# A change to a kernel

A Trainium2 kernel in Tile for eight cores. Each change is traced through the code before it is run; then its result is given, and at the end why.

## The inputs

From the reference program:

~~~python
D_MODEL = 2048
BATCH = 1
SEQ = 256
DEPTH = 2
D_A = D_MODEL // 2
A_HEAD = 128
A_HEADS = D_A // A_HEAD
A_CHUNK = 128
D_B = D_MODEL // 2
B_GROUPS = 4
B_GROUP = D_B // B_GROUPS
B_WINDOWS = (2, 4, 8, 16)
D_C = D_MODEL
C_HEAD = 128
C_HEADS = D_C // C_HEAD
C_CHUNK = 64
D_FF = 5632
CONV_W = 3
N_EVEN = (DEPTH + 1) // 2
N_ODD = DEPTH // 2
ALPHA = (2 * DEPTH) ** 0.25
BETA = (8 * DEPTH) ** -0.25
LN_EPS = 1e-5
kernel_name = 'hybrid_gmlp_pool_hgrn2_convffn_deepnorm'
_first_inputs = setup_float32
_narrow_inputs = setup_float32
~~~

The reference program's inputs, by name, type and shape, before any split over the cores:

~~~text
x: bfloat16 [1, 256, 2048]
ev_w_in: bfloat16 [1, 2048, 3072]
ev_ln_v_g: bfloat16 [1, 1024]
ev_ln_v_b: bfloat16 [1, 1024]
ev_w_s: bfloat16 [1, 8, 128, 128]
ev_b_s: bfloat16 [1, 8, 128]
ev_w_pool: bfloat16 [1, 4, 256, 256]
ev_pool_scale: bfloat16 [1, 1024]
ev_w_out: bfloat16 [1, 2048, 2048]
od_w_in: bfloat16 [1, 2048, 8192]
od_norm_g: bfloat16 [1, 2048]
od_w_out: bfloat16 [1, 2048, 2048]
lb_param: bfloat16 [2, 2048]
ffn_w_up: bfloat16 [2, 2048, 11264]
ffn_conv_w: bfloat16 [2, 3, 11264]
ffn_conv_b: bfloat16 [2, 11264]
ffn_w_down: bfloat16 [2, 5632, 2048]
ln1_g: bfloat16 [2, 2048]
ln1_b: bfloat16 [2, 2048]
ln2_g: bfloat16 [2, 2048]
ln2_b: bfloat16 [2, 2048]
~~~

## The kernel

This version passes the check below. Parts that the changes do not touch are left out, as marked.

~~~python
import numpy as np
import ml_dtypes
import concourse.bass as bass
import concourse.tile as tile
import concourse.bass_isa as bass_isa
from concourse import mybir
from concourse.masks import make_identity
BF = mybir.dt.bfloat16
F32 = mybir.dt.float32
I32 = mybir.dt.int32
ALU = mybir.AluOpType
AF = mybir.ActivationFunctionType
AX = mybir.AxisListType
ET = mybir.EngineType
ALL = ("core_a", "core_b", "hbm")
T = 256
D = 2048
FF = 5632
FC = FF // 8
KT = D // 128
EPS = 1e-5
ALPHA = 4 ** 0.25
MAGIC = float(0x5F3759DF)
RB, RC, RS = 3.334403111768857, 4.997372851347683, 2.662969228817982
def input_shard_spec():
    return {
        "ev_w_out": (None, ALL, None),
        "od_norm_g": (None, ALL),
        "od_w_out": (None, ALL, None),
        "lb_param": (None, ALL),
        "ffn_w_down": (None, ALL, None),
    }
# ... lines 33 to 48 left out
def kernel(tc, ins, outs):
# ... lines 50 to 57 left out
    with es:
# ... lines 59 to 64 left out
        HT = range(2)
        xg = [act.tile([128, 8, 256], BF, name=f"xg{h}") for h in HT]
        recv = [act.tile([128, 8, 256], BF, name=f"recv{h}") for h in HT]
        send = [act.tile([128, 8, KT, 16], BF, name=f"send{h}") for h in HT]
        stg = act.tile([128, 8, 4], F32, name="stg")
        xres = [act.tile([128, KT, 16], F32, name=f"xres{h}") for h in HT]
# ... lines 71 to 77 left out
        queue = []
        last = {}
        def pump(n, after=None):
            for _ in range(n):
                if queue:
                    queue.pop(0)(after)
                    after = None
        def wdma(out_ap, in_ap, depth=2):
            queue.append(lambda after: wdma_now(out_ap, in_ap, depth, after))
        def wdma_now(out_ap, in_ap, depth=2, after=None):
            d = nc.sync.dma_start(out=out_ap, in_=in_ap)
            if after is not None:
                tc.add_manual_dep(d.ins, after.ins.name, sync, reason="an exchange first")
            if depth and len(chain) >= depth:
                tc.add_manual_dep(d.ins, chain[-depth].ins.name, sync, reason="few loads in flight")
            chain.append(d)
            for _ in range(1 if "up" in last else 2):
                if small:
                    small.pop(0)()
            return d
        ev = es.enter_context(ExitStack())
        evp = ev.enter_context(tc.sbuf_pool(name="evp", bufs=1))
        zb = cst.tile([128, 512], BF, name="zb")
        nc.vector.memset(zb[:], 0.0)
        def keep_warm(n):
            p = ps.tile([128, 512], F32, tag="out", bufs=2, name="p_warm")
            for _ in range(n):
                nc.tensor.matmul(p[:], zb[:, 0:128], zb[:], start=True, stop=True)
        keep_warm(8)
        warm = cst.tile([128, 1], F32, name="warm")
# ... lines 108 to 110 left out
        for h in HT:
            t = evp.tile([128, D], BF, name=f"xs{h}")
# ... lines 113 to 116 left out
        w2 = evp.tile([128, KT, 256], BF, name="w2")
        w1 = evp.tile([128, KT, 256], BF, name="w1")
        def ev_in(t, base, kq, n=8):
            return nc.sync.dma_start(
                out=t[:, n * kq:n * kq + n, :],
                in_=ins["ev_w_in"][0][128 * n * kq:128 * n * (kq + 1), bass.ds(base, 256)]
                .rearrange("(k p) c -> p k c", p=128))
        for kh in range(2):
            ev_in(w2, pid * 256 + 1024, kh)
        wsr = evp.tile([128, 2, 128], BF, name="wsr")
        band = evp.tile([128, 3, 128], BF, name="band")
        pscol = evp.tile([128, 2], BF, name="pscol")
        vgb = evp.tile([128, 2, 256], BF, name="vgb")
        rcnt = evp.tile([128, 19], F32, name="rcnt")
# ... lines 131 to 138 left out
        rows1 = evp.tile([128, 128], BF, name="rows1")
# ... lines 140 to 147 left out
        wpool = evp.tile([128, 2, 256], BF, name="wpool")
        nc.sync.dma_start(out=wpool[:], in_=ins["ev_w_pool"][0][bass.ds(p4, 1)]
                          .rearrange("o (k p) d -> p (o k) d", p=128))
        bsr = evp.tile([128, 256], BF, name="bsr")
        rone = evp.tile([128, 128], BF, name="rone")
# ... lines 153 to 156 left out
        rows2 = evp.tile([128, 128], BF, name="rows2")
        nc.vector.memset(rows2[:], 0.0)
        cw, cb = ins["ffn_conv_w"], ins["ffn_conv_b"]
        CWROW, CBROW = {}, {}
# ... lines 161 to 176 left out
        ngb = cst.tile([128, 256], BF, name="ngb")
        small.append(lambda: nc.sync.dma_start(out=ngb[:], in_=ins["od_norm_g"][:, :].broadcast_to([128, 256])))
        brow = cst.tile([128, 256], BF, name="brow")
# ... lines 180 to 182 left out
        ta = wgt.tile([128, KT, 768], BF, name="ta")
        tb = wgt.tile([128, KT, 640], BF, name="tb")
        wdn = wgt.tile([128, 6, D], BF, name="wdn")
# ... lines 186 to 198 left out
        def load_down(l):
            w = ins["ffn_w_down"][l]
            nq = 2 + 2 * l
            for q in range(nq):
                c = slice(D // nq * q, D // nq * (q + 1))
                wdma(wdn[:, 0:2, c], w[0:256, c].rearrange("(k p) c -> p k c", p=128), depth=3 + l)
                wdma(wdn[64:128, 5, c], w[256:320, c], depth=3 + l)
                wdma(wdn[:, 2:5, c], w[320:704, c].rearrange("(k p) c -> p k c", p=128), depth=3 + l)
        ident = cst.tile([128, 128], BF, name="ident")
        make_identity(nc, ident[:])
        upper = cst.tile([128, 128], BF, name="upper")
# ... lines 210 to 212 left out
        bmask = cst.tile([128, 128], BF, name="bmask")
        nc.vector.tensor_copy(out=bmask[:], in_=upper[:])
        nc.vector.memset(bmask[0:64, 64:128], 0.0)
        zeros = cst.tile([128, 64], F32, name="zeros")
        nc.vector.memset(zeros[:], 0.0)
        actT = [act.tile([128, 6, 128], BF, name=f"actT{h}") for h in HT]
        for h in HT:
            nc.gpsimd.memset(actT[h][0:64, 5, :], 0.0)
        hs = act.tile([128, 11, 2 + T], F32, name="hs")
        nc.vector.memset(hs[:, :, 0:2], 0.0)
        wpar = cst.tile([128, 1], F32, name="wpar")
# ... lines 224 to 226 left out
        def newton(x, tag):
            n = x.shape[-1]
            yi = tmp.tile([128, n], I32, name="nw_i" + tag)
# ... lines 230 to 233 left out
            t = tmp.tile([128, n], F32, name="nw_t" + tag)
# ... lines 235 to 238 left out
            q = tmp.tile([128, n], F32, name="nw_q" + tag)
            nc.vector.scalar_tensor_tensor(out=q[:], in0=t[:], scalar=-RB, in1=t[:], op0=ALU.add, op1=ALU.mult)
            yield
            z = tmp.tile([128, n], F32, name="nw_z" + tag)
            nc.vector.scalar_tensor_tensor(out=z[:], in0=q[:], scalar=RC, in1=y, op0=ALU.add, op1=ALU.mult)
            return z
        def drain(g):
            while True:
                try:
                    next(g)
                except StopIteration as e:
                    return e.value
        def steps(gen, n):
            for _ in range(n):
                next(gen, None)
        def drive(main, side, n):
            while True:
                try:
                    next(main)
                except StopIteration as e:
                    return e.value
                for _ in range(n):
                    next(side, None)
        def bc_t(col):
            return col.rearrange("p (c o) -> p c o", o=1).broadcast_to([128, KT, 16])
        def bc_c(row):
            return row.rearrange("p (o t) -> p o t", o=1).broadcast_to([128, KT, 16])
        def reduce_scatter(h):
            sem = next(sem_iter)
            n = cc.remote_dma_broadcast_einops(
                recv[h][:], send[h][:].rearrange("p s c t -> p s (c t)"), remote_sem=sem,
                rearrange="R p S f -> S p R f")
            cc.wait_inc(sem, n, acquire=[recv[h][:]])
        def layer_norm(h, gcol, bcol, pe, rows=False, stat=False, late=False):
            r = recv[h]
            s = tmp.tile([128, KT, 16], F32, name="ln_s", bufs=2)
            sf = s[:].rearrange("p c t -> p (c t)")
            xf = xres[h][:].rearrange("p c t -> p (c t)")
            if pe:
                part = ps.tile([128, 256], F32, tag="m", name="p_ln")
                n = 6 if stat else 8
                for k in range(n):
                    last["sum"] = nc.tensor.matmul(part[:], ident[:], r[:, k, :], start=(k == 0), stop=(k == n - 1))
                if stat:
                    for k in (6, 7):
# ... lines 284 to 286 left out
            else:
                t1 = tmp.tile([128, 4, 256], BF, name="ln_t1", bufs=1)
                nc.vector.tensor_tensor(out=t1[:], in0=r[:, 0:4, :], in1=r[:, 4:8, :], op=ALU.add)
                yield
                t2 = tmp.tile([128, 2, 256], F32, name="ln_t2", bufs=1)
# ... lines 292 to 299 left out
            sq = tmp.tile([128, KT, 16], F32, name="ln_sq", bufs=2)
            m2 = tmp.tile([128, 16], F32, name="ln_m2")
            st = tmp.tile([128, 32], F32, name="ln_st")
            ar = tmp.tile([128, 32], F32, name="ln_ar")
            if pe:
                nc.scalar.activation(sq[:], s[:], AF.Square)
            last["red"] = nc.vector.tensor_reduce(out=st[:, 0:16], in_=s[:].rearrange("p c t -> p t c"), axis=AX.X, op=ALU.add)
            nc.gpsimd.partition_all_reduce(ar[:, 0:16], st[:, 0:16], 128, bass_isa.ReduceOp.add)
            yield
# ... lines 309 to 314 left out
            mt = tmp.tile([128, 16], F32, name="ln_mv")
# ... lines 316 to 319 left out
            d = tmp.tile([128, KT, 16], F32, name="ln_d", bufs=2)
# ... lines 321 to 323 left out
            var = tmp.tile([128, 16], F32, name="ln_var")
# ... lines 325 to 342 left out
            if rows:
                xb = tmp.tile([128, 2, 16, 8], BF, name="ln_xr")
# ... lines 345 to 352 left out
            xb = tmp.tile([128, KT, 16], BF, name="ln_xb")
            last["xb", h] = nc.vector.tensor_tensor(out=xb[:], in0=d[:], in1=bc_t(bcol), op=ALU.add)
            yield
            return xb, d
        def all_gather(h, xb):
            sem = next(sem_iter)
            n = cc.remote_dma_broadcast_einops(
                xg[h][:], xb, remote_sem=sem, repeat="R p f -> S p R f")
            cc.wait_inc(sem, n, acquire=[xg[h][:]])
        def proj_out(h, lhs, rhs, nk, evac="av", late=(), early=3):
            tiles = {}
            units = ((0, 4), (4, 4), (8, 4), (12, 2), (14, 2))
            def mm(q, ks, first, last_):
                c0, n = units[q]
                if first:
                    if late and q == 3 and early > 3:
                        tiles[q] = ps.tile([128, 4, 128], F32, tag="up", name="p_out")
                    elif q == 2:
                        tiles[q] = ps.tile([128, 4, 128], F32, tag="m", name="p_out")
                    else:
                        tiles[q] = ps.tile([128, 4, 128], F32, tag="out", bufs=2, name="p_out")
# ... lines 374 to 383 left out
            for q, (c0, n) in enumerate(units):
# ... lines 385 to 390 left out
                if evac[q % len(evac)] == "a":
                    last["out", h] = nc.scalar.copy(out=dst, in_=src)
                else:
                    last["out", h] = nc.vector.tensor_copy(out=dst, in_=src)
                yield
            reduce_scatter(h)
        def post(which, l, h, alone=False, stat=False, late=False):
            xb, d = yield from layer_norm(h, ln_col(which, 0, l), ln_col(which, 1, l), alone, stat=stat, late=late)
            all_gather(h, xb[:].rearrange("p c t -> p (c t)"))
            yield
            last["ln", h] = nc.vector.tensor_tensor(out=xres[h][:], in0=d[:], in1=bc_t(ln_col(which, 1, l)), op=ALU.add)
        xT = [evp.tile([128, KT, 128], BF, name=f"xT{h}") for h in HT]
        for h in HT:
            for q in range(2):
                p = ps.tile([128, 8, 128], BF, tag="up", name="p_t")
# ... lines 406 to 412 left out
        vst = evp.tile([128, 2, 2], F32, name="vst")
        vg, xbs = [], []
        pv = [ps.tile([128, 256], F32, tag="m", name=f"p_v{h}") for h in HT]
# ... lines 416 to 419 left out
        g16 = evp.tile([128, 256], F32, name="g16")
        for h in HT:
            g = evp.tile([128, 256], F32, name=f"vg{h}")
            nc.scalar.activation(g[:], pv[h][:], AF.Gelu_apprx_tanh, accum_out=vst[:, h, 0:1])
            q = evp.tile([128, 256], F32, name="vsq")
            stat = nc.scalar.activation(q[:], g[:], AF.Square, accum_out=vst[:, h, 1:2])
            vg.append(g)
            t = evp.tile([128, 256], BF, name=f"xbs{h}")
            nc.vector.tensor_copy(out=t[:], in_=pv[h][:])
            xbs.append(t)
            if h == 0:
                nc.vector.tensor_scalar(out=g16[:], in0=vgb[:, 0, :], scalar1=role[:, 0:1], scalar2=32 / RS,
                                        op0=ALU.mult, op1=ALU.mult)
                psc = evp.tile([128, 2], F32, name="psc")
                nc.vector.tensor_scalar(out=psc[:], in0=pscol[:], scalar1=role[:, 1:2], scalar2=None, op0=ALU.mult)
                vb1 = evp.tile([128, 256], BF, name="vb1")
                nc.vector.tensor_scalar(out=vb1[:], in0=vgb[:, 1, :], scalar1=role[:, 0:1], scalar2=None, op0=ALU.mult)
            nc.vector.tensor_tensor(out=g[:], in0=g[:], in1=g16[:], op=ALU.mult)
        wout = evp.tile([128, 2, D], BF, name="wout")
# ... lines 439 to 442 left out
        xown = evp.tile([32, D], BF, name="xown")
# ... lines 444 to 448 left out
        pu = [ps.tile([128, 2, 128], F32, tag="m", name=f"p_u{h}") for h in HT]
        def u_part(kh, h, j):
            for k in range(8 * kh, 8 * kh + 8):
                nc.tensor.matmul(pu[h][:, j, :], w1[:, k, 128 * j:128 * j + 128], xT[h][:, k, :],
                                 start=(k == 0 and j == 0), stop=(k == KT - 1 and j == 1))
        u_part(0, 0, 0)
        u_part(0, 0, 1)
        wsT = evp.tile([128, 2, 128], BF, name="wsT")
        p = ps.tile([128, 2, 128], BF, tag="out", bufs=2, name="p_ws")
# ... lines 458 to 462 left out
        pT = [evp.tile([128, 2, 128], BF, name=f"pT{h}") for h in HT]
        for h in HT:
            p = ps.tile([128, 2, 128], F32, tag="up", name="p_pool")
# ... lines 466 to 480 left out
        ug = [evp.tile([128, 2, 128], F32, name=f"ug{h}") for h in HT]
        def u_gelu(h):
            g = ug[h]
            nc.scalar.activation(g[:], pu[h][:], AF.Gelu_apprx_tanh)
            nc.scalar.activation(g[:, 0, :], g[:, 0, :], AF.Identity, bias=psc[:, 0:1], scale=role[:, 0:1])
        def u_rest(h):
            g = ug[h]
            nc.vector.tensor_scalar(out=g[:, 1, :], in0=g[:, 1, :], scalar1=role[:, 0:1], scalar2=psc[:, 1:2],
                                    op0=ALU.mult, op1=ALU.add)
# ... lines 490 to 492 left out
        u_part(1, 0, 1)
        u_gelu(0)
        pg = [ps.tile([128, 2, 128], F32, tag="up", name=f"p_gate{h}") for h in HT]
        def pool_part(h):
            for i in range(2):
                for j in range(2):
                    nc.tensor.matmul(pg[h][:, i, :], wpool[:, j, 128 * i:128 * i + 128], pT[h][:, j, :],
                                     start=(i == 0 and j == 0), stop=False)
                nc.tensor.matmul(pg[h][:, i, :], rone[:], bsr[:, 128 * i:128 * i + 128], start=False, stop=False)
        pool_part(0)
        vs = evp.tile([128, 2, 2], F32, name="vs")
        nc.vector.tensor_reduce(out=vs[:].rearrange("p h s -> p (h s)"),
                                in_=stg[:, 0:4, :].rearrange("p r f -> p f r"), axis=AX.X, op=ALU.add)
        vvar = evp.tile([128, 2], F32, name="vvar")
        nc.vector.scalar_tensor_tensor(out=vvar[:], in0=vs[:, :, 0], scalar=1.0 / 1024, in1=vs[:, :, 0],
                                       op0=ALU.mult, op1=ALU.mult)
        nvm = evp.tile([128, 2], F32, name="nvm")
        nc.vector.tensor_scalar(out=nvm[:], in0=vs[:, :, 0], scalar1=-1.0 / 1024, scalar2=None, op0=ALU.mult)
        nc.vector.scalar_tensor_tensor(out=vvar[:], in0=vs[:, :, 1], scalar=1024 * EPS, in1=vvar[:],
                                       op0=ALU.add, op1=ALU.subtract)
        ng = newton(vvar[:], "v")
        def v_center(h):
            nc.vector.scalar_tensor_tensor(out=vg[h][:], in0=g16[:], scalar=nvm[:, h:h + 1], in1=vg[h][:],
                                           op0=ALU.mult, op1=ALU.add)
        next(ng)
        next(ng)
        v_center(0)
        vr = drain(ng)
        ys = []
        ys = [evp.tile([128, 2, 128], BF, name=f"y0{h}") for h in HT]
        def v_norm(h):
            vb = evp.tile([128, 256], BF, name=f"vnb{h}")
            nc.vector.scalar_tensor_tensor(out=vb[:], in0=vg[h][:], scalar=vr[:, h:h + 1], in1=vb1[:],
                                           op0=ALU.mult, op1=ALU.add)
            return vb
        def gate(h, vb):
            for j in range(2):
                nc.tensor.matmul(pg[h][:, j, :], vb[:, 128 * j:128 * j + 128], wsT[:, j, :], start=False, stop=(j == 1))
        def mix(h):
            nc.vector.tensor_tensor(out=ys[h][:], in0=pg[h][:], in1=ug[h][:], op=ALU.mult)
        def mix_out(h):
            return proj_out(h, lambda k, c: wout[:, k, 128 * c:128 * c + 128], lambda k: ys[h][:, k, :], 2,
                            "avava" if h else "vaaav")
        u_part(1, 1, 0)
        gate(0, v_norm(0))
        u_rest(0)
        mix(0)
        v_center(1)
        vnb1 = v_norm(1)
        u_part(1, 1, 1)
        u_gelu(1)
        mo = mix_out(0)
        steps(mo, 2)
        pool_part(1)
        gate(1, vnb1)
        u_rest(1)
        mix(1)
        drain(mo)
        p = ps.tile([128, KT, 32], BF, tag="m", name="p_own")
        for ct in range(KT):
            nc.tensor.transpose(p[:, ct, :], xown[:, 128 * ct:128 * ct + 128], ident[0:32, 0:32])
        for h in HT:
            nc.scalar.copy(out=xres[h][:], in_=p[:, :, 16 * h:16 * h + 16])
        drain(mix_out(1))
        lcols = cst.tile([128, 128], F32, name="lcols")
        p = ps.tile([128, 128], BF, tag="up", name="p_col")
        nc.tensor.transpose(p[:], rows1[:], ident[:])
        for b in range(2):
            nc.scalar.activation(lcols[:].rearrange("p (w b c) -> p w b c", w=2, b=2)[:, :, b, :],
                                 p[:].rearrange("p (w b c) -> p w b c", w=2, b=2)[:, :, b, :],
                                 AF.Copy, scale=1.0 if b else D ** 0.5 / RS)
        load_up(0)
        load_down(0)
        pump(3)
        last["up"] = True
        pump(1, last["out", 0])
        def conv_col(l, j, i, t):
            if i == 2:
                at = 80 + l * 3 + j if j < 3 else 86 + l
            else:
                at, nt = (CWROW if j < 3 else CBROW)[0 if t < 2 else 2]
                at += ((l * 3 + j if j < 3 else l) * 2 + i) * nt + (t if t < 2 else t - 2)
            return c2[:, at:at + 1]
        def ln_col(which, b, l):
            at = ((which - 1) * 2 + b) * 32 + l * 16
            return lcols[:, at:at + 16]
        c2 = cst.tile([128, 128], F32, name="c2")
        def param_cols():
            p = ps.tile([128, 128], BF, tag="up", name="p_col")
            nc.tensor.transpose(p[:], rows2[:], ident[:])
            nc.scalar.copy(out=c2[:], in_=p[:])
        def merge(a, b, na, nb):
            live = [a, b]
            while live:
                for g, n in ((a, na), (b, nb)):
                    for _ in range(n):
                        if g in live:
                            try:
                                next(g)
                            except StopIteration:
                                live.remove(g)
        pa, pb = post(1, 0, 0, True, True), post(1, 0, 1, True)
        steps(pa, 1)
        pump(4, last["sum"])
        while small:
            small.pop(0)()
        steps(pa, 10)
        nc.scalar.activation(warm[:], warm[:], AF.Silu)
        steps(pb, 1)
        steps(pa, 2)
        steps(pb, 1)
        pump(2, last["red"])
        drain(pb)
        drain(pa)
        pump(1, last["ln", 0])
        pump(100)
        keep_warm(10)
        param_cols()
        ev.close()
        odt = es.enter_context(tc.sbuf_pool(name="odt", bufs=1, reuse_waits="tile"))
        odp = es.enter_context(tc.sbuf_pool(name="odp", bufs=1, reuse_waits="tile"))
        def xrhs(h, k):
            return xg[h][:, :, 16 * k:16 * k + 16]
        def up_lhs(i, t):
            if i == 2:
                return lambda k: ta[:, k, 256:384]
            if (i == 0) == (t < 2):
                o = 128 * t if i == 0 else 384 + 128 * (t - 2)
                return lambda k: ta[:, k, o:o + 128]
            o = 128 * t if i == 1 else 256 + 128 * (t - 2)
            return lambda k: tb[:, k, o:o + 128]
        def up_conv(l, h, t, p, kinds, tail=None):
            o = 2 + 128 * h
            s0 = 2 * t if t < 5 else 10
            lo, n = min(i % 2 for i in kinds), len(kinds)
            nc.scalar.copy(out=hs[:, s0 + lo:s0 + lo + n, o:o + 128], in_=p[:, lo:lo + n, :])
            av = {}
            for i in kinds:
                av[i % 2] = tmp.tile([128, 128], F32, name=f"cv{i}", bufs=4)
                nc.scalar.activation(av[i % 2][:], p[:, i % 2, :], AF.Identity, bias=conv_col(l, 3, i, t),
                                     scale=conv_col(l, 2, i, t))
            for k, sh in ((1, 1), (0, 2)):
                for i in kinds:
                    a = av[i % 2]
                    nc.vector.scalar_tensor_tensor(out=a[:], in0=hs[:, s0 + i % 2, o - sh:o - sh + 128],
                                                   scalar=conv_col(l, k, i, t), in1=a[:], op0=ALU.mult, op1=ALU.add)
                if k and tail:
                    tail()
                if k and last.get("hook"):
                    last.pop("hook")()
            return av
        def ffn_up(l, h, pairs, split_at=()):
            tail = None
            for t in pairs:
                kinds = (0, 1) if t < 2 else (1, 0) if t < 5 else (2,)
                split = t in split_at or (t == pairs[-1] and t < 5)
                av = {}
                for part in ([(i,) for i in kinds] if split else [kinds]):
                    p = ps.tile([128, 2, 128], F32, tag="up", name="p_up")
                    for i in part:
                        w = up_lhs(i, t)
                        for k in range(KT):
                            nc.tensor.matmul(p[:, i % 2, :], w(k), xrhs(h, k), start=(k == 0), stop=(k == KT - 1))
                    yield
                    av.update(up_conv(l, h, t, p, part, tail))
                    tail = None
                    if part[-1] == kinds[-1]:
                        def tail(t=t, av=av, parts=(0, 1), keep={}):
                            if 0 in parts:
                                keep[t] = tmp.tile([128, 128], F32, name="sa")
                            sa = keep[t]
                            if t < 5:
                                if 0 in parts:
                                    nc.scalar.activation(sa[:], av[0][:], AF.Silu)
                                if 1 not in parts:
                                    return
                                nc.vector.tensor_tensor(out=actT[h][:, t, :], in0=sa[:], in1=av[1][:], op=ALU.mult)
                            else:
                                nc.scalar.activation(sa[64:128, :], av[0][0:64, :], AF.Silu)
                                nc.vector.tensor_tensor(out=actT[h][64:128, 5, :], in0=sa[64:128, :],
                                                        in1=av[0][64:128, :], op=ALU.mult)
                    yield
            if t < 5:
                tail(parts=(0,))
                yield
                tail(parts=(1,))
            else:
                tail()
        def ffn_down(l, h):
            return proj_out(h, lambda k, c: wdn[:, k, 128 * c:128 * c + 128], lambda k: actT[h][:, k, :], 6,
                            "avava" if (l, h) == (0, 0) else "aaava" if l and h else "a", late=(3, 4) if l or h else (4,), early=4 if l or h else 2)
        def adv(main, n, side=None, m=0):
            for _ in range(n):
                next(main, None)
                if side is not None:
                    steps(side, m)
        def ffn(l):
            drain(ffn_up(l, 1, (0, 1)))
            drain(ffn_up(l, 0, (5,)))
            drain(ffn_up(l, 1, (5,)))
            drain(ffn_up(l, 0, (2, 3, 4)))
            up = ffn_up(l, 1, (2, 3), (2,))
            adv(up, 2)
            drain(ffn_down(l, 0))
            pump(9, last["out", 0])
            side_a = post(2, l, 0, True, late=2)
            def ln_step():
                steps(side_a, 1)
            adv(up, 5)
            ln_step()
            adv(up, 2)
            ln_step()
            drain(up)
            ln_step()
            up = ffn_up(l, 1, (4,))
            adv(up, 1)
            ln_step()
            last["hook"] = ln_step
            adv(up, 1)
            steps(side_a, 2)
            adv(up, 1)
            ln_step()
            last["hook"] = ln_step
            adv(up, 1)
            ln_step()
            adv(up, 1)
            ln_step()
            drain(up)
            drive(ffn_down(l, 1), side_a, 3)
            drain(side_a)
            pump(3, last["ln", 0])
            pump(2, last["out", 1])
        wod = [odp.tile([128, KT, 256], BF, name=f"wod{i}") for i in range(2)]
        wig = odp.tile([128, KT, 2, 256], BF, name="wig")
        for i in (1, 0, 2, 3):
            for kh in range(4):
                dst = (wod[i][:, 4 * kh:4 * kh + 4, :] if i < 2 else wig[:, 4 * kh:4 * kh + 4, i - 2, :])
                wdma(dst, ins["od_w_in"][0][512 * kh:512 * kh + 512, bass.ds(pid * 256 + 2048 * i, 256)]
                     .rearrange("(k p) c -> p k c", p=128), depth=3)
        wodo = odp.tile([128, 2, D], BF, name="wodo")
        for k in range(2):
            for q in range(2):
                wdma(wodo[:, k, 1024 * q:1024 * q + 1024],
                     ins["od_w_out"][0][128 * k:128 * k + 128, 1024 * q:1024 * q + 1024], depth=3)
        pump(len(queue) - 14)
        drain(ffn_up(0, 0, (0, 1)))
        lbt = cst.tile([128, 2], F32, name="lbt")
        nc.vector.tensor_tensor(out=lbt[:], in0=c2[:, 88:90], in1=c2[:, 90:92], op=ALU.subtract)
        nc.scalar.activation(lbt[:], lbt[:], AF.Tanh, scale=0.5)
        lc1 = cst.tile([128, 2], F32, name="lc1")
        nc.vector.tensor_scalar(out=lc1[:], in0=lbt[:], scalar1=0.25, scalar2=0.25, op0=ALU.mult, op1=ALU.add)
        lc0 = cst.tile([128, 2], F32, name="lc0")
        nc.vector.tensor_scalar(out=lc0[:], in0=lc1[:], scalar1=-1.0, scalar2=1.0, op0=ALU.mult, op1=ALU.add)
        lcm = cst.tile([128, 2], F32, name="lcm")
        nc.vector.tensor_scalar(out=lcm[:], in0=lc1[:], scalar1=-1.0, scalar2=None, op0=ALU.mult)
        ngr = cst.tile([128, 256], F32, name="ngr")
        nc.vector.tensor_scalar(out=ngr[:], in0=ngb[:], scalar1=0.5 / RS, scalar2=None, op0=ALU.mult)
        ngh = cst.tile([128, 2], F32, name="ngh")
        nc.vector.tensor_scalar(out=ngh[:], in0=c2[:, 92:94], scalar1=0.5 / RS, scalar2=None, op0=ALU.mult)
        half = cst.tile([128, 2], F32, name="half")
        nc.vector.memset(half[:], 0.0)
        nc.vector.memset(half[0:64, 0:1], 1.0)
        nc.vector.memset(half[64:128, 1:2], 1.0)
        ffn(0)
        nc.sync.dma_start(out=brow[:], in_=brow_in)
        load_up(1)
        load_down(1)
        pump(16)
        Sw = [None]
        decay_to_end = [odp.tile([128, 2, 2, 64], F32, name=f"decay{h}") for h in HT]
        for h in HT:
            nc.gpsimd.memset(decay_to_end[h][:, :, :, 63:64], 1.0)
        qpad = [odp.tile([128, 2, 192], BF, name=f"qpad{h}") for h in HT]
        for h in HT:
            nc.gpsimd.memset(qpad[h][:, :, 64:128], 0.0)
        Sb = [[None, None], [None, None]]
        od = [{}, {}]
        def od_proj(h):
            pfq = [ps.tile([128, 2, 128], F32, tag="m", name=f"p_{n}") for n in "fq"]
            od[h]["p"] = pfq
            xc = odp.tile([128, KT, 128], BF, name="xc")
            nc.vector.tensor_copy(out=xc[:].rearrange("p c (r t) -> p c r t", r=8),
                                  in_=xg[h][:].rearrange("p r (c t) -> p c r t", t=16))
            for i in range(2):
                for hd in range(2):
                    for k in range(KT):
                        nc.tensor.matmul(pfq[i][:, hd, :], wod[1 - i][:, k, 128 * hd:128 * hd + 128],
                                         xrhs(h, k), start=(k == 0), stop=(k == KT - 1))
                    yield
            pi = ps.tile([128, 256], F32, tag="m", name="p_i")
            pg = ps.tile([128, 2, 128], F32, tag="m", name="p_g")
            od[h]["pig"] = pi, pg
            for k in range(KT):
                nc.tensor.matmul(pi[:], xc[:, k, :], wig[:, k, 0, :], start=(k == 0), stop=(k == KT - 1))
                if k % 8 == 7:
                    yield
            if h:
                for k in range(KT):
                    nc.tensor.matmul(pg[:].rearrange("p d e -> p (d e)"), xc[:, k, :], wig[:, k, 1, :],
                                     start=(k == 0), stop=(k == KT - 1))
                    if k % 4 == 3:
                        yield
                return
            for hd in range(2):
                for k in range(KT):
                    nc.tensor.matmul(pg[:, hd, :], wig[:, k, 1, 128 * hd:128 * hd + 128], xrhs(h, k),
                                     start=(k == 0), stop=(k == KT - 1))
                    if k % 4 == 3:
                        yield
        def od_elem(h):
            pf, pq = od[h]["p"]
            th = odt.tile([128, 2, 128], F32, name="od_th")
            qs = odt.tile([128, 2, 128], F32, name="od_qs")
            f = odt.tile([128, 2, 128], F32, name="od_f")
            kk = odt.tile([128, 2, 128], F32, name="od_k")
            F = odt.tile([128, 2, 2, 64], F32, name=f"od_F{h}")
            kd = odt.tile([128, 2, 128], BF, name=f"od_kd{h}")
            G = decay_to_end[h]
            f4 = f[:].rearrange("p d (n c) -> p d n c", c=64)
            rl = odt.tile([128, 2, 2], F32, name="od_rl")
            od[h].update(F=F, kd=kd)
            nc.scalar.activation(th[:], pf[:], AF.Tanh, scale=0.5)
            for hd in range(2):
                nc.scalar.activation(f[:, hd, :], th[:, hd, :], AF.Identity, bias=lc0[:, hd:hd + 1],
                                     scale=lc1[:, hd:hd + 1])
            yield
            for hd in range(2):
                for n in range(2):
                    nc.vector.tensor_tensor_scan(out=F[:, hd, n, :], data0=f4[:, hd, n, :],
                                                 data1=zeros[:], initial=1.0, op0=ALU.mult, op1=ALU.add)
                    if hd == 0 and n == 0:
                        for j in range(2):
                            nc.scalar.activation(kk[:, j, :], th[:, j, :], AF.Identity, bias=lc1[:, j:j + 1],
                                                 scale=lcm[:, j:j + 1])
                    yield
                    nc.vector.tensor_tensor_scan(out=G[:, hd, n, 62::-1], data0=f4[:, hd, n, 63:0:-1],
                                                 data1=zeros[:, 0:63], initial=1.0, op0=ALU.mult, op1=ALU.add)
                    yield
            nc.scalar.activation(qs[:], pq[:], AF.Silu)
            nc.vector.reciprocal(rl[:], F[:, :, :, 63])
            yield
            nc.vector.tensor_tensor(out=kd[:], in0=kk[:], in1=G[:].rearrange("p d n c -> p d (n c)"), op=ALU.mult)
            yield
            for hd in range(2):
                for n in range(2):
                    nc.vector.scalar_tensor_tensor(out=qpad[h][:, hd, 128 * n:128 * n + 64],
                                                   in0=qs[:, hd, 64 * n:64 * n + 64], scalar=rl[:, hd, n:n + 1],
                                                   in1=F[:, hd, n, :], op0=ALU.mult, op1=ALU.mult)
                    yield
        def od_val(h):
            vb = odt.tile([128, 2, 128], BF, name=f"od_vb{h}")
            nc.scalar.copy(out=vb[:].rearrange("p d e -> p (d e)"), in_=od[h]["pig"][0][:])
            od[h]["vb"] = vb
        def od_gate(h):
            gg = odt.tile([128, 2, 128], F32, name=f"od_gg{h}")
            od[h]["gg"] = gg
            gt = odt.tile([128, 2, 128], F32, name="od_gt")
            nc.scalar.activation(gt[:], od[h]["pig"][1][:], AF.Tanh, scale=0.5)
            od[h]["gt"] = gt
        def od_gain(h, hd=0):
            gg, gt = od[h]["gg"], od[h]["gt"]
            if h:
                nc.vector.scalar_tensor_tensor(out=gg[:].rearrange("p d e -> p (d e)"),
                                               in0=gt[:].rearrange("p d e -> p (d e)"), scalar=1.0, in1=ngr[:],
                                               op0=ALU.add, op1=ALU.mult)
                return
            if hd:
                nc.vector.tensor_scalar(out=gg[:, 1, :], in0=gt[:, 1, :], scalar1=1.0, scalar2=ngh[:, 1:2],
                                        op0=ALU.add, op1=ALU.mult)
            else:
                nc.scalar.activation(gg[:, 0, :], gt[:, 0, :], AF.Identity, bias=ngh[:, 0:1], scale=ngh[:, 0:1])
        def od_attn(h):
            kd, F = od[h]["kd"], od[h]["F"]
            three = {"tag": "m"} if h else {"tag": "up"}
            pt = ps.tile([128, 2, 128], BF, tag="up", name="p_kT")
            for hd in range(2):
                nc.tensor.transpose(pt[:, hd, :], kd[:, hd, :], ident[:])
            p = ps.tile([128, 2, 128], F32, tag="up", name="p_att")
            for hd in range(2):
                rhs = qpad[h][:, hd, :].rearrange("p (n c) -> p n c", c=64)[:, 0:3:2, :]
                nc.tensor.matmul(p[:, hd, :], kd[:, hd, :], rhs, start=True, stop=True)
            kT = odt.tile([128, 2, 128], BF, name="od_kT")
            nc.scalar.copy(out=kT[:], in_=pt[:])
            vb = od[h]["vb"]
            vc = odt.tile([128, 2, 2, 128], BF, name="od_vc")
            def scores():
                nc.vector.tensor_tensor(out=at[:], in0=p[:],
                                        in1=bmask[:].rearrange("p (o t) -> p o t", o=1).broadcast_to([128, 2, 128]),
                                        op=ALU.mult)
            at = odt.tile([128, 2, 128], BF, name="od_at")
            if h == 0:
                scores()
            for n in range(1 if h else 2):
                nc.vector.tensor_scalar(out=vc[:, n], in0=vb[:], scalar1=half[:, n:n + 1], scalar2=None, op0=ALU.mult)
            if h == 1:
                sb = odt.tile([128, 2, 128], BF, name="od_sb10")
                Sb[1][0] = sb
                s1 = odt.tile([128, 2, 128], F32, name="od_s1")
                for hd in range(2):
                    nc.vector.tensor_scalar(out=s1[:, hd, :], in0=Sw[0][:, hd, :], scalar1=F[:, hd, 0, 63:64],
                                            scalar2=F[:, hd, 1, 63:64], op0=ALU.mult, op1=ALU.mult)
                scores()
                for hd in range(2):
                    nc.scalar.activation(sb[:, hd, :], Sw[0][:, hd, :], AF.Copy, scale=F[:, hd, 0, 63:64])
            yield
            pu = ps.tile([128, 2, 2, 128], F32, name="p_upd", **three)
            for hd in range(2):
                for n in range(1 if h else 2):
                    nc.tensor.matmul(pu[:, hd, n, :], kT[:, hd, :], vc[:, n, hd, :], start=True, stop=True)
            sw = odt.tile([128, 2, 128], F32, name=f"od_sw{h}")
            sb = odt.tile([128, 2, 128], BF, name=f"od_sb{h}1")
            Sb[h][1] = sb
            for hd in range(2):
                if h == 0:
                    nc.scalar.activation(sb[:, hd, :], pu[:, hd, 0, :], AF.Copy, scale=F[:, hd, 1, 63:64])
                else:
                    nc.vector.scalar_tensor_tensor(out=sb[:, hd, :], in0=pu[:, hd, 0, :], scalar=F[:, hd, 1, 63:64],
                                                   in1=s1[:, hd, :], op0=ALU.mult, op1=ALU.add)
            yield
            p = ps.tile([128, 2, 128], F32, name="p_o", **three)
            for hd in range(2):
                terms = [(at[:, hd, :], vb[:, hd, :])]
                for n in range(2):
                    if Sb[h][n] is not None:
                        terms.append((qpad[h][:, hd, 64 * n:64 * n + 128], Sb[h][n][:, hd, :]))
                for i, (a, b) in enumerate(terms):
                    nc.tensor.matmul(p[:, hd, :], a, b, start=(i == 0), stop=(i == len(terms) - 1))
            ss = odt.tile([128, 2], F32, name="od_ss")
            junk = odt.tile([128, 2, 128], F32, name="od_junk")
# ... lines 922 to 924 left out
            if h == 0:
                src = odt.tile([128, 2, 128], F32, name="od_o")
                nc.scalar.copy(out=src[:], in_=p[:])
            yield
            def next_state():
                Sw[0] = sw
                for hd in range(2):
                    u0 = odt.tile([128, 128], F32, name="od_u0")
                    nc.scalar.copy(out=u0[:], in_=pu[:, hd, 1, :])
                    nc.vector.scalar_tensor_tensor(out=sw[:, hd, :], in0=pu[:, hd, 0, :], scalar=F[:, hd, 1, 63:64],
                                                   in1=u0[:], op0=ALU.mult, op1=ALU.add)
# ... lines 936 to 943 left out
            y = odt.tile([128, 2, 128], BF, name="od_y")
# ... lines 945 to 956 left out
        def od_turn(h):
            y = od[h]["y"]
            pt = ps.tile([128, 2, 128], BF, tag="up", name="p_yT")
            for hd in range(2):
                nc.tensor.transpose(pt[:, hd, :], y[:, hd, :], ident[:])
            yT = odt.tile([128, 2, 128], BF, name="od_yT")
            if h:
                nc.scalar.copy(out=yT[:], in_=pt[:])
            else:
                nc.vector.tensor_tensor(out=yT[:], in0=pt[:], in1=od[h]["gg"][:], op=ALU.mult)
            od[h]["yT"] = yT
        def od_out(h):
            yT = od[h]["yT"]
            return proj_out(h, lambda k, c: wodo[:, k, 128 * c:128 * c + 128], lambda k: yT[:, k, :], 2, "avava")
# ... lines 971 to 998 left out
        drain(ln)
        pump(1, last["ln", 1])
        keep_warm(2)
        drain(od_out(0))
        pump(10, last["out", 0])
        od[0]["next"]()
        pr, ln, el, at = od_proj(1), post(1, 1, 0, True), od_elem(1), od_attn(1)
# ... lines 1006 to 1021 left out
        steps(ln, 3)
        pump(len(queue) - 7, last["xb", 0])
        drain(el)
        steps(at, 1)
# ... lines 1026 to 1029 left out
        def post_final(h, pe, stat=False):
            xb, _ = yield from layer_norm(h, ln_col(2, 0, 1), ln_col(2, 1, 1), pe, True, stat)
            p = ps.tile([128, 2, 128], BF, tag="up", name="p_fin")
            for q in range(2):
                nc.tensor.transpose(p[:, q, :], xb[:, q].rearrange("p t c -> p (t c)"), ident[:])
            rows = odt.tile([128, 256], BF, name=f"rows{h}")
            nc.vector.tensor_tensor(out=rows[:], in0=p[:].rearrange("p q d -> p (q d)"), in1=brow[:], op=ALU.add)
            yield
            all_gather(h, rows[:])
        def store(h, after=None):
            d = nc.sync.dma_start(
                out=out[128 * h:128 * h + 128, :].rearrange("(R t) (c j) -> (t c) R j", t=16, j=256),
                in_=xg[h][:])
            if after is not None:
                tc.add_manual_dep(d.ins, after.ins.name, sync, reason="the last exchange first")
        up = ffn_up(1, 0, (0, 1, 5, 2, 3, 4), (0, 1))
        adv(up, 1)
        steps(at, 1)
        drain(at)
        adv(up, 1)
        adv(up, 1)
        adv(up, 2)
        od_turn(1)
        adv(up, 2)
        drain(od_out(1))
        pump(100, last["out", 1])
        adv(up, 3)
        adv(up, 1)
        side = post(1, 1, 1, True)
        steps(side, 1)
        adv(up, 1)
        steps(side, 2)
        adv(up, 1)
        steps(side, 3)
        last["hook"] = lambda: steps(side, 1)
        adv(up, 1)
        adv(up, 2)
        steps(side, 1)
        adv(up, 1)
        last["hook"] = lambda: steps(side, 1)
        adv(up, 2)
        steps(side, 1)
        drain(up)
        drain(side)
        drain(ffn_down(1, 0))
        side = post_final(0, True)
        up = ffn_up(1, 1, (0, 5, 1, 2, 3, 4))
        adv(up, 4)
        steps(side, 1)
        drain(up)
        down = ffn_down(1, 1)
        adv(down, 4)
        steps(side, 10)
        drain(down)
# ... lines 1084 to 1086 left out
        steps(side, 1)
        store(0, last["sum"])
        drain(side)
        store(1)
~~~

## The check

Each version is built for the chip and then run in the instruction-level simulator with its race detector on. The run must end, and the outputs must be finite and agree with the reference within bounds. A version can fail by a data race, a semaphore race, a deadlock, NaN or inf, wrong values, a read of memory that it has not written, or a refusal by the build. The simulator fills memory that was never written with NaN and refuses most reads of bytes that still belong to an earlier tile. Tile gives a tile its slot at its first write; tiles of one tag take their slots in the order in which the code first writes them, while other ready work may be reordered; a deadlock over slots is found when the kernel is built. The race detector takes semaphore waits and drains, with what follows from them, as order. Queue order serves between TensorE's matmuls and transposes, except in the row-tile case below; on another engine it does not order a compute instruction's write after an earlier compute instruction's read, whatever the distance. It also counts as data races, when nothing orders them, two engines on one PSUM bank and 32-partition quadrant, reads included; two matmuls from different row tiles of one tiling mode into one bank and quadrant; and two Pool instructions in which different Q7 cores both read or both write the same 16 partitions, the cores being counted from each operand's start partition. A wait on an engine's compute instruction covers its earlier compute instructions. Most reads of SBUF or PSUM bytes last written under another tensor's name are refused, padding included.

## Change 1, to the kernel above

~~~diff
--- before.py
+++ after.py
@@ -690,34 +690,32 @@
             drain(ffn_up(l, 1, (0, 1)))
             drain(ffn_up(l, 0, (5,)))
             drain(ffn_up(l, 1, (5,)))
-            drain(ffn_up(l, 0, (2, 3, 4)))
             up = ffn_up(l, 1, (2, 3), (2,))
+            adv(up, 1)
+            up_a = ffn_up(l, 0, (2, 3, 4))
+            adv(up_a, 2)
+            adv(up, 1)
+            drain(up_a)
             adv(up, 2)
             drain(ffn_down(l, 0))
             pump(9, last["out", 0])
             side_a = post(2, l, 0, True, late=2)
             def ln_step():
                 steps(side_a, 1)
-            adv(up, 5)
+            adv(up, 3)
+            up4 = ffn_up(l, 1, (4,))
+            adv(up4, 1)
+            drain(up)
+            adv(up4, 1)
+            steps(side_a, 2)
+            adv(up4, 1)
+            steps(side_a, 2)
+            last["hook"] = ln_step
+            adv(up4, 1)
+            steps(side_a, 2)
+            adv(up4, 1)
             ln_step()
-            adv(up, 2)
-            ln_step()
-            drain(up)
-            ln_step()
-            up = ffn_up(l, 1, (4,))
-            adv(up, 1)
-            ln_step()
-            last["hook"] = ln_step
-            adv(up, 1)
-            steps(side_a, 2)
-            adv(up, 1)
-            ln_step()
-            last["hook"] = ln_step
-            adv(up, 1)
-            ln_step()
-            adv(up, 1)
-            ln_step()
-            drain(up)
+            drain(up4)
             drive(ffn_down(l, 1), side_a, 3)
             drain(side_a)
             pump(3, last["ln", 0])
~~~

### Trace

1. The diff, in order.
 a. In `ffn(l)`, `drain(ffn_up(l, 0, (2, 3, 4)))` becomes `up_a`. `up` (h=1, pairs (2, 3)) is created first and advanced 1, then `up_a` 2, then `up` 1, then `up_a` is drained. Touches PSUM tag `up`, tmp tags `cv0`, `cv1`, `sa`, and `hs`, `actT[0]`, `actT[1]`.
 b. `adv(up, 5)` becomes `adv(up, 3)`. `up4` (h=1, pair 4) is created and advanced 1 before `drain(up)`. Same buffers.
 c. The `side_a` steps are regrouped and one of the two hooks goes. Touches PSUM tag `m` (`p_ln`), the `ln_*` tags, and the issue position of `all_gather(0)`.
 d. `drain(up)` becomes `drain(up4)`.

2. Yields. `ffn_up(l,1,(2,3),(2,))`: t=2 splits through `split_at`, t=3 because it is last, and kinds are (1, 0). Y1 follows the t2 kind-1 matmuls, Y2 its conv, Y3/Y4 are t2 kind 0, Y5/Y6 t3 kind 1, Y7/Y8 t3 kind 0, Y9 follows `tail(parts=(0,))`, then `tail(parts=(1,))` ends it. `up_a`: t=2 whole (Y1, Y2), t=3 whole (Y3, Y4), t=4 split (Y5 to Y8), Y9, end. `up4`: Y1/Y2 kind 1, Y3/Y4 kind 0, Y5, end. New order: X = h1 t2 kind-1 matmuls; Y = h0 t2 matmuls and conv; conv of X; rest of `up_a`; h1 t2 kind 0 matmuls and conv (Y4); `ffn_down(l, 0)`; `up` to Y7; `up4` kind-1 matmuls; rest of `up`; rest of `up4`.

3. Does h=1 read its two halo columns before h=0 writes them? For h=1, o = 130, and the taps read `hs[:, s0 + i % 2, o - sh:o - sh + 128]`, so columns 129 and 128 come from h=0. For t=2, s0 = 4. The h=0 copy writes `hs[:, 4:6, 2:130]` inside `up_a`'s second step. The conv of X is emitted by the later `adv(up, 1)` and reads slot 5, so the write comes first in code and Tile records a read after write. For t=3 (slots 6, 7) and t=4 (slots 8, 9) all of `up_a` has been drained. X's early step emits matmuls only, which read `xg[1]`, `ta`; no stale halo.

4. PSUM tag `up`. First writes run X, Y, h0 t3, h0 t4 kind 1, h0 t4 kind 0, h1 t2 kind 0. X stays live while Y is written, so two slots are needed where one sufficed. With a single slot a cycle would exist: Y waits for X's conv, and X's `cv1` comes after Y's `cv1` in tag order. The pool's `bufs` is not printed; it covers `m` and `up` with `out` at two, out of eight banks, so up to three each fit. With two or more slots, Y's own conv frees Y without depending on anything later, X's conv follows, and h0 t3 takes either slot. At `up4`, t3 kind 0 and t4 kind 1 are both live, and `drain(up)` frees the first without needing a further `up` slot. `ffn_down(0, 0)` has early=2, so its q=3 tile is not in `up`. The only open point is that unprinted count.

5. Could the four `cv1` slots lock up? First writes of `cv1`: #1 h0 t2, #2 h1 t2, #3 h0 t3, #4 h0 t4, #5 h1 t3, #6 h1 t4. #2 lives until h1's t2 tail, which runs inside the t3 kind-1 conv after #5 is written. #1 is freed by h0's t2 tail inside the t3 conv, after #3. When #4 is written, at most #2 and #3 are still needed, besides #1 if its tail lags; four slots hold that. #5 takes #1's slot, whose last reader is earlier code that needs nothing from #5. #6 follows with #2 released by the t2 tail. `cv0`: h0 t2, h0 t3, h0 t4, h1 t2, h1 t3, h1 t4; only h1 t2 spans generators, and it starts after `up_a` is finished. Four slots suffice for both tags.

6. `sa`. Each is written by `tail(0)` and read by `tail(1)`. `up_a` finishes inside its drain, `up`'s last pair inside `drain(up)`, and `up4`'s Y5 to end has only a `side_a` step between. No two generators hold an `sa` at once, so even one slot does. `keep={}` is made anew with each `def tail`, and `av` is bound as a default, so interleaving does not mix them.

7. Is `actT` complete before each down projection? `actT[0][:, 2..4]` are finished in `drain(up_a)` before `ffn_down(l, 0)`; columns 0, 1, 5 are from earlier passes. `actT[1][:, 2]` is written in `up`'s t3 conv tail, column 3 in `drain(up)`, column 4 in `drain(up4)`, before `ffn_down(l, 1)`. All present.

8. Open accumulation groups. X's 16 matmuls stop at k=15 before Y's start, in another tile and bank. In a whole pair, kind 1 completes before kind 0's start clears the bank's bits. The Trainium skill says this clears written-bits and not data, so kind 1's half stays. `up_conv` copies only `lo:lo + n`, so an unwritten half of a split tile is not read.

9. Remote writes into `xg[0]` and `recv`. A peer's `all_gather(0)` may land once it holds this core's `reduce_scatter(0)`. That exchange comes after `ffn_down(l, 0)`, which consumes `actT[0]`, which depends on every h=0 `ffn_up` matmul reading `xg[0]`. No h=0 read has moved past it. All `xg[1]` reads, `up4`'s included, precede `reduce_scatter(1)` through `actT[1]`.

10. The hook and step counts. Before: 11 `side_a` steps ahead of `drive`. Now 2 + 2 + 1 (hook) + 2 + 1 = 8. The hook is set before the `adv(up4, 1)` that goes from Y3 to Y4; that conv pops it at k=1. It advances `side_a` from inside `up4`, so no generator re-enters itself. Nothing remains in `last["hook"]`.

11. Does the semaphore order change? `all_gather(0)` takes `next(sem_iter)` when reached. `drive` gives 3 steps after each of nine yields of `ffn_down(l, 1)`, so up to 8 + 27 = 35 steps precede `reduce_scatter(1)`. The yields of `layer_norm` are partly left out (newton's too), but the printed callers spend about a dozen steps on it, so `all_gather(0)` should still come first. All cores run one program, so any order is the same on each. `drain(side_a)` still precedes `pump(3, last["ln", 0])`, and `last["ln", 0]` is set.

12. Does `p_ln` in `m` collide with `ffn_down(l, 1)`'s q=2 tile? The sum is formed in the first steps and 8 run before the down projection, so its readers come earlier in code than that tile's first write. `ln_s`, `ln_sq` and `ln_d` have two slots and only `side_a` uses them here. The hidden part of `layer_norm` runs the same instructions in the same order.

13. Weights. Within `ffn(0)` the pumps keep their places relative to `ffn_down`. `load_up(1)` is queued only after `ffn(0)`, so `ta` and `tb` are not overwritten under the moved matmuls. `ffn` is called only with l=0.

14. Weighing. No fault is met on the printed lines. The riskiest new access is X's conv reading h0's last two columns of `hs`; the `adv(up_a, 2)` before the second `adv(up, 1)` closes it. The residual risk is a slot deadlock in `up` if that tag had one slot, plus unseen layer-norm lines. The forecast is a pass.

Verdict before the run: it passes the check (chance of passing: 90 in 100).

### Result

The version passed the check.

## Why change 1 passed

A near version read memory that it had not written, or went out of bounds:

~~~text
concourse.bass_interp.WorkerFailure: Worker process crashed during simulation: 1 (exit code 1), 2 (exit code 1), 3 (exit code 1), 4 (exit code 1), 5 (exit code 1), 6 (exit code 1), 7 (exit code 1), 8 (exit code 1)
Worker 1 raised RuntimeError: Attempt to read data for sbuf tensor hs_199 (id: 42) accessed memory that's partially uninitialized
(The other workers' errors are in this exception's `raised`, and on stderr.)
~~~

From that version to this one:

~~~diff
--- before.py
+++ after.py
@@ -692,6 +692,9 @@
             drain(ffn_up(l, 1, (5,)))
             up = ffn_up(l, 1, (2, 3), (2,))
-            adv(up, 2)
-            drain(ffn_up(l, 0, (2, 3, 4)))
+            adv(up, 1)
+            up_a = ffn_up(l, 0, (2, 3, 4))
+            adv(up_a, 2)
+            adv(up, 1)
+            drain(up_a)
             adv(up, 2)
             drain(ffn_down(l, 0))
~~~

The change starts the h=1 pair-2 matmuls before h=0's pairs 2, 3 and 4. The easiest thing to break was the convolution's halo. For h=1, `o = 2 + 128 * h` is 130, so the taps `hs[:, s0 + i % 2, o - sh:o - sh + 128]` begin at columns 129 and 128, which only the h=0 copy into `hs[:, s0 + lo:s0 + lo + n, o:o + 128]` fills (columns 2 to 129).

In this version the first `adv(up, 1)` emits only matmuls. `adv(up_a, 2)` then emits the h=0 pair-2 copy and convolution, and only the second `adv(up, 1)` emits the h=1 taps. Tile therefore records a read after the write.

The near version had `adv(up, 2)` before `drain(ffn_up(l, 0, (2, 3, 4)))`. Its second step emitted the h=1 pair-2 convolution, kind 1, on slot 5, whose columns 128 and 129 no instruction had yet written. The simulator stopped with `hs` "partially uninitialized", which fits those two columns. The deciding rule comes from code and message: emission order sets the dependence, and a VectorE read of bytes never written is refused.

On a chip. No chip run of this version is shown, and a pass in the simulator leaves that open.

The trace in hindsight. The forecast was right. Step 3 decided it: X's first step emits matmuls alone, and "the write comes first in code". Step 5 has one false clause: it says that of the `cv0` tiles "only h1 t2 spans generators", but h0 t2's `cv0`, written in `adv(up_a, 2)` and last read by the tail inside `drain(up_a)`, is live across the second `adv(up, 1)` as well. That step writes only `cv1`, so the count of four slots stands. The build and run settle step 4's open count for `up`, whose `bufs` is not printed: two live tiles fitted. They also settle step 5's four slots for `cv0` and `cv1`. Steps 11 and 12 leaned on left-out `layer_norm` lines, and step 11 on `newton`'s too; step 11's "about a dozen steps" was an estimate, and the passing run bears out only that the resulting order is sound.

To carry over. When generator steps that share a buffer are interleaved, find which yield separates the matmuls from the convolution, and check that each halo column's writer is emitted before the first step that reads it.
